# A change to a kernel

A Trainium2 kernel in raw Bass. Each change is traced through the code before it is run; then its result is given, and at the end why.

## The inputs

From the reference program:

~~~python
D_MODEL = 1024
BATCH = 1
SEQ = 512
DEPTH = 1
CONV_WIDTH = D_MODEL
CONV_TAPS = 3
POOL_WIDTH = D_MODEL
POOL_WINDOWS = (2, 4, 8, 16)
N_POOL_GROUPS = len(POOL_WINDOWS)
POOL_GROUP = POOL_WIDTH // N_POOL_GROUPS
N_BRANCHES = 2
IN_COLS = 3 * CONV_WIDTH + POOL_WIDTH + N_BRANCHES * D_MODEL
PEER_HEADS = 8
N_KEYS = 128
N_EXPERTS = N_KEYS * N_KEYS
PEER_TOPK = 16
QUERY_DIM = 256
HALF_QUERY = QUERY_DIM // 2
TOKEN_CHUNK = 128
EPS = 1e-6
kernel_name = "hybrid_shortconv_pool_peer_block"
_drawn_inputs = setup_inputs
def setup_inputs(seed: int = 0) -> dict:
    key = jax.random.key(seed)
    ks = jax.random.split(key, 18)
    f32 = jnp.float32
    L, D = DEPTH, D_MODEL
    nrm = lambda k, shape, sc: (jax.random.normal(k, shape, f32) * sc)
    return {
        "x": jax.random.normal(ks[0], (BATCH, SEQ, D), f32),
        "norm_mix_g": 1.0 + nrm(ks[1], (L, D), 0.02),
        "w_in": nrm(ks[2], (L, D, IN_COLS), D ** -0.5),
        "conv_w": nrm(ks[3], (L, CONV_TAPS, CONV_WIDTH), CONV_TAPS ** -0.5),
        "w_conv_out": nrm(ks[4], (L, CONV_WIDTH, D), CONV_WIDTH ** -0.5),
        "pool_w": nrm(ks[5], (L, N_POOL_GROUPS, POOL_GROUP, POOL_GROUP), POOL_GROUP ** -0.5),
        "pool_scale": 1.0 + nrm(ks[6], (L, POOL_WIDTH), 0.02),
        "w_pool_out": nrm(ks[7], (L, POOL_WIDTH, D), POOL_WIDTH ** -0.5),
        "w_out": nrm(ks[8], (L, D, D), D ** -0.5),
        "norm_ffn_g": 1.0 + nrm(ks[9], (L, D), 0.02),
        "w_query": nrm(ks[10], (L, D, PEER_HEADS * QUERY_DIM), D ** -0.5),
        "sub_keys": nrm(ks[11], (L, PEER_HEADS, 2, N_KEYS, HALF_QUERY), HALF_QUERY ** -0.5),
        "expert_u": nrm(ks[12], (L, N_EXPERTS, D), D ** -0.5),
        "expert_v": nrm(ks[13], (L, N_EXPERTS, D), 0.5),
        "norm_final_g": 1.0 + nrm(ks[14], (D,), 0.02),
    }
def setup_inputs(seed=0):
    import zlib
    import numpy as np
    out = dict(_drawn_inputs(seed))
    spreads = {}
    factors = {}
    for name, (base, spread) in spreads.items():
        noise = np.random.default_rng([zlib.crc32(name.encode()), seed]).standard_normal(out[name].shape)
        drawn = base * np.exp(spread * noise) if base else spread * noise
        out[name] = __import__('jax').numpy.asarray(drawn.astype(out[name].dtype))
    for name, factor in factors.items():
        out[name] = (out[name] * factor).astype(out[name].dtype)
    return out
~~~

## The kernel

This version passes the check below. Parts that the changes do not touch are left out, as marked.

~~~python
from contextlib import ExitStack
import numpy as np
import concourse.bass as bass
import concourse.mybir as mybir
F32, F32R, U32 = mybir.dt.float32, mybir.dt.float32r, mybir.dt.uint32
BF16 = mybir.dt.bfloat16
ALU, ACT, AX = mybir.AluOpType, mybir.ActivationFunctionType, mybir.AxisListType
P = 128
T = 512
D = 1024
NB = D // P
TAPS = 3
WINDOWS = (2, 4, 8, 16)
PAD = max(WINDOWS)
HEADS = 8
TOPK = 16
KEYS = 128
HALVES = 2 * HEADS
CHUNKS = T // P
EPS = 1e-6
X_PARTS = 4
RAW_GROUPS = 2
WARM_PRODUCTS = 24
HALF = D // 2
SLOTS = 4
LOWEST = -3.4028234663852886e38
N_IN, N_POOL = 4 * NB, len(WINDOWS)
AT_POOL = N_IN
AT_GATE = AT_POOL + N_POOL
AT_OUT = AT_GATE + 4 * NB
AT_QUERY = AT_OUT + NB
AT_U = AT_QUERY + HALVES
AT_V = AT_U + KEYS
N_TILES = AT_V + KEYS
GT = P
DT = T - GT
DENSE = slice(GT, T)
PAIRS = HEADS * TOPK
ROW_SLOTS = 4
TOP_A, LOW_B = 4, 4
WIDE = TOP_A * TOPK
CANDS = WIDE + (TOPK - TOP_A) * LOW_B
PAIRS_OF_HEADS = HEADS // 2
TOPK_STEPS = CHUNKS * PAIRS_OF_HEADS - 4
ONEHOT_AT = TOPK_STEPS + 3
ROUND = 2
TOKENS_PER_ROUND = 64
ROUNDS = DT // TOKENS_PER_ROUND
PLAIN_AT = ONEHOT_AT + ROUND * ROUNDS
U_STEPS = KEYS // SLOTS
TOKENS_PER_GROUP = 4
GROUPS_PER_ROUND = TOKENS_PER_ROUND // TOKENS_PER_GROUP
MASKED = 16
MASKS_PER_ROUND = TOKENS_PER_ROUND // MASKED
GATE_PARTS = 3
DOTS_TOPK = 3
DOTS_BEFORE = (1, 1, 1, 1, 1, 1, 1, 2, 1, 1, 1, 1)
DOTS_ROUND = (1, 1, 1, 1, 1, 1, 1, 2)
DOTS_PLAIN = (2, 2, 1, 2)
ROWS_V = (DOTS_TOPK * (TOPK_STEPS // 2 - 1) + sum(DOTS_BEFORE) + ROUNDS * sum(DOTS_ROUND)
          + (U_STEPS - 1 - PLAIN_AT) * sum(DOTS_PLAIN))
KEPT_STEPS = 5
assert U_STEPS - KEPT_STEPS >= PLAIN_AT and KEPT_STEPS == 5
PIECE = 32
N_PIECES = DT // PIECE
BLOCK = 4
E2_BLOCK = BLOCK * SLOTS
G_FIRST = (2 * SLOTS - 1, SLOTS)
USES_GATE = NB
USES_OUT = USES_GATE + NB
USES_QUERY = USES_OUT + NB // SLOTS
USES_U = USES_QUERY + HALVES // SLOTS
USES_V = USES_U + U_STEPS
COL_G_MIX, COL_G_FFN, COL_G_FIN, COL_SCALE, COL_CONV = 0, 8, 16, 24, 32
COL_INV = COL_CONV + TAPS * NB
N_PARAMS = COL_INV + PAD
def g_spans(block):
    first = SLOTS * (BLOCK * block - KEPT_STEPS)
    if first >= 0:
        return ((first, first + E2_BLOCK),)
    if first + E2_BLOCK <= 0:
        return ((first + KEYS, first + KEYS + E2_BLOCK),)
    return ((first + KEYS, KEYS), (0, first + E2_BLOCK))
def g_pieces(block, m):
    first = G_FIRST[min(block, 2) - 1]
    tiles = E2_BLOCK - first
    done = lambda n: -(-N_PIECES * n // tiles) if n > 0 else 0
    return range(done(m - first), done(m - first + 1))
def ds(i, n=1):
    return bass.ds(i, n)
class MemoryMap:
    def __init__(self, nc, at):
        self.nc, self.at = nc, at
    def __call__(self, name, shape, dtype=F32):
        size = (2 if dtype == BF16 else 4) * int(np.prod(shape[1:]))
        tensor = self.nc.alloc_sbuf_tensor_at(name, shape, dtype, offset=self.at)
        self.at += (size + 31) // 32 * 32
        return tensor
class Chain:
    def __init__(self, engine, sem):
        self.engine, self.sem, self.count, self.base = engine, sem, 0, 0
    def enter(self, i, per_pass):
        self.start, self.per_pass, self.count = self.base + self.count, per_pass, 0
        self.base = i * per_pass + self.start
    def leave(self, passes):
        assert self.count == self.per_pass, (self.count, self.per_pass)
        self.base, self.count = self.start + passes * self.per_pass, 0
    def did(self, instruction):
        instruction.then_inc(self.sem, 1)
        self.count += 1
    def wait(self):
        self.engine.wait_ge(self.sem, self.base + self.count)
    def hold(self, carrier):
        self.wait()
        self.engine.sem_inc(carrier, 1)
def build(nc, x_t, params_d, w_in_d, pool_d, gate_d, w_out_d, query_d, keys_d, u_d, v_d, u_rows, out_d,
          act_dram, g_dram):
    ctx = ExitStack()
    with ctx:
        fixed = MemoryMap(nc, (nc.sbuf_base + 31) // 32 * 32)
        h_t = fixed("h_t", [P, NB, T])
# ... lines 122 to 129 left out
        row_stat = fixed("row_stat", [P, T])
        stat = fixed("stat", [P, 5, CHUNKS])
        warm = fixed("warm", [P, 3])
        ones = fixed("ones", [P, P])
# ... lines 134 to 136 left out
        params = fixed("params", [P, N_PARAMS])
# ... lines 138 to 203 left out
        g_in = [region(f"g_in{k}", [P, N_PIECES, E2_BLOCK, PIECE])
                for k, region in enumerate((v_part, MemoryMap(nc, xn_at)))]
        a_f = v_part("a_f", [P, 2, DT])
        a_hi = v_part("a_hi", [P, SLOTS, DT], F32R)
        a_lo = v_part("a_lo", [P, SLOTS, DT], F32R)
        assert v_part.at <= peer.at
        def kept_at(k, b):
            if k == 0:
                return act_in[:, b, :]
            if k == 1:
                if b < 2:
                    return (e1, e2)[b][:].rearrange("p c h r -> p (c h r)")[:, 0:DT]
                return (gate_t, gate_rest)[b - 2][:]
            if k < KEPT_STEPS - 1:
                return kept[:, k - 2, b, :]
            return act_out[:, b, :]
        squares = MemoryMap(nc, xn_at)("squares", [P, NB, T])
        out_sb = MemoryMap(nc, fixed.at)("out_sb", [P, NB, T])
        bank = [ctx.enter_context(nc.psum_tensor(f"bank{b}", [P, T], F32)) for b in range(8)]
        def sem(name):
            return ctx.enter_context(nc.semaphore(name))
# ... lines 225 to 233 left out
        consts = sem("consts")
        squared = sem("squared")
        added = sem("added")
        summed = sem("summed")
        h_ready = sem("h_ready")
        xg_h, xg_l = sem("xg_h"), sem("xg_l")
# ... lines 240 to 255 left out
        masks_ready = sem("masks_ready")
        onehots_used = sem("onehots_used")
        g_copied = sem("g_copied")
        g_stored = [sem(f"g_stored{k}") for k in range(2)]
        act_loaded = [sem(f"act_loaded{b}") for b in range(SLOTS // 2)]
        g_loaded = [sem(f"g_loaded{k}") for k in range(2)]
        af_ready, ah_ready, al_ready = sem("af_ready"), sem("ah_ready"), sem("al_ready")
        acc_done = sem("acc_done")
        h2_ready, out_ready, out_stored = sem("h2_ready"), sem("out_ready"), sem("out_stored")
        x_turned, x_tok_ready = sem("x_turned"), sem("x_tok_ready")
        rows_loaded = [sem(f"rows_loaded{k}") for k in range(ROW_SLOTS)]
        wait_carried = sem("wait_carried")
        experts_ready = sem("experts_ready")
        v_rows_used = sem("v_rows_used")
        rows_used = sem("rows_used")
        dots_gelu = sem("dots_gelu")
        tok_done = sem("tok_done")
        var_ready, root_ready = sem("var_ready"), sem("root_ready")
        diag_ready = sem("diag_ready")
        spread, spread_copied = sem("spread"), sem("spread_copied")
        warmed = sem("warmed")
        held = sem("held")
        dve_step = sem("dve_step")
        block = ctx.enter_context(nc.Block())
        def load_x(engine, k):
            blocks = slice(k * NB // X_PARTS, (k + 1) * NB // X_PARTS)
            engine.dma_start(h_t[:, blocks, :], x_t[:, blocks, :]).then_inc(x_loaded[k], 16)
        @block.sync
        def _(sp):
            def load_raw(source, k, n, slot):
                if not isinstance(n, int) or n >= SLOTS:
                    sp.wait_ge(lo_done, n - SLOTS + 1)
                sp.dma_start(w_raw[:, slot, :], source[ds(k), :, :].rearrange("o p d -> (o p) d")
                             ).then_inc(raw_loaded[slot], 16)
            def load_all(source, first, count, start=0):
                with sp.Fori(start // SLOTS, count // SLOTS) as i:
                    for b in range(SLOTS):
                        load_raw(source, SLOTS * i + b, SLOTS * i + (first + b), b)
            sp.dma_start(params[:], params_d).then_inc(params_loaded, 16)
            for half, loaded in ((0, half_loaded), (1, raw_loaded[0])):
                columns = slice(half * HALF, (half + 1) * HALF)
                sp.dma_start(w_raw[:, 0, columns], w_in_d[0, :, columns]).then_inc(loaded, 16)
            load_x(sp, 2)
            for b in range(1, SLOTS):
                load_raw(w_in_d, b, b, b)
# ... lines 301 to 304 left out
            for k in range(HALVES):
                if k == 2 * SLOTS:
                    sp.wait_ge(job_done, AT_QUERY)
                    sp.dma_start(keys_t[:], keys_d).then_inc(keys_loaded, 16)
                load_raw(query_d, k, AT_QUERY + k, k % SLOTS)
            def load_g(block, piece):
                at = 0
                for begin, end in g_spans(block):
                    sp.dma_start(g_in[block % 2][:, piece, at:at + end - begin, :], g_dram[:, piece, begin:end, :]
                                 ).then_inc(g_loaded[block % 2], 16)
                    at += end - begin
            load_all(u_d, AT_U, KEYS - N_PIECES)
            for k in range(2):
                sp.wait_ge(g_stored[k], 16 * N_PIECES // 2)
            for piece in range(N_PIECES):
                e2 = KEYS - N_PIECES + piece
                load_raw(u_d, e2, AT_U + e2, e2 % SLOTS)
                load_g(0, piece)
            def load_v_group(g):
                e2 = SLOTS * (g - KEPT_STEPS) % KEYS
                for b in range(SLOTS):
                    load_raw(v_d, e2 + b, SLOTS * g + (AT_V + b), b)
                    if b % 2 == 1 and g >= KEPT_STEPS:
                        sp.wait_ge(af_ready, b + 1 if g == KEPT_STEPS else SLOTS * (g - 1) + b + 1)
                        sp.wait_ge(act_stored[b // 2], 16 * (g - KEPT_STEPS + 1))
                        sp.dma_start(act_in[:, b - 1:b + 1, :].rearrange("p b t -> p (b t)"), act_dram[(e2 + b) // 2]
                                     ).then_inc(act_loaded[b // 2], 16)
                    block, m = g // BLOCK + 1, SLOTS * (g % BLOCK) + b
                    if block < U_STEPS // BLOCK:
                        if block == 1 and m == G_FIRST[0]:
                            sp.wait_ge(job_done, AT_V)
                        elif block > 1 and m == G_FIRST[1]:
                            sp.wait_ge(af_ready, E2_BLOCK * (block - 1))
                        for piece in g_pieces(block, m):
                            load_g(block, piece)
            for g in range(U_STEPS):
                load_v_group(g)
            for j in range(NB):
                sp.wait_ge(out_ready, j + 1)
                sp.dma_start(out_d[:, j, :], out_sb[:, j, :]).then_inc(out_stored, 16)
            sp.wait_ge(out_stored, 16 * NB)
        @block.gpsimd
        def _(pool):
            pool.memset(ones[:], 1.0).then_inc(consts, 1)
            pool.memset(z_pad[:, 0:TAPS - 1], 0.0).then_inc(consts, 1)
            pool.memset(p_pad[:, 0:PAD], 0.0).then_inc(consts, 1)
            pool.memset(ident[:], 0.0).then_inc(consts, 1)
            pool.iota(iota_place[:], pattern=[[1, TOPK], [0, TOPK]], base=0, channel_multiplier=0,
                      allow_small_or_imprecise_dtypes=True).then_inc(consts, 1)
            pool.iota(iota_key[:], pattern=[[1, KEYS], [0, 2]], base=0, channel_multiplier=0,
                      allow_small_or_imprecise_dtypes=True).then_inc(consts, 1)
            pool.wait_ge(consts, 6)
            pool.affine_select(out=ident[:], in_=ident[:], compare_op=ALU.not_equal, fill=1.0, base=0,
                               pattern=[[-1, P]], channel_multiplier=1).then_inc(consts, 1)
            def gather(table, r, slot):
                pool.indirect_dma_start(out=rows[:, slot, :], out_offset=None,
                                        in_=table.rearrange("a p d -> (a p) d"),
                                        in_offset=bass.IndirectOffsetOnAxis(ap=expert[:, r:r + 1], axis=0)
                                        ).then_inc(rows_loaded[slot], 16)
            pool.wait_ge(experts_ready, 1)
            pool.wait_ge(x_turned, 2)
            for r in range(PAIRS):
                if r >= ROW_SLOTS:
                    pool.wait_ge(rows_used, r - ROW_SLOTS + 1)
                pool.sem_inc(wait_carried, 1)
                gather(u_rows, r, r % ROW_SLOTS)
            for r in range(PAIRS):
                if r < ROW_SLOTS:
                    pool.wait_ge(rows_used, PAIRS - ROW_SLOTS + r + 1)
                else:
                    pool.wait_ge(v_rows_used, r - ROW_SLOTS + 1)
                pool.sem_inc(wait_carried, 1)
                gather(v_d, r, r % ROW_SLOTS)
        @block.scalar
        def _(act):
            def load_root_table(count):
                act.activation(warm[:, count - 1:count], ones[:, 0:1], ACT.Sqrt).then_inc(warmed, 1)
            def root(count):
                act.wait_ge(var_ready, count)
                act.activation(stat[:, 1, :], stat[:, 0, :], ACT.Sqrt).then_inc(root_ready, 1)
            def split_weight(n, slot, times):
                act.wait_ge(raw_loaded[slot], 16 * times)
                if not isinstance(n, int) or n >= SLOTS:
                    act.wait_ge(job_done, n - SLOTS + 1)
                act.activation(w_hi[:, slot, :], w_raw[:, slot, :], ACT.Copy).then_inc(hi_done, 1)
            load_x(act, 0)
            load_x(act, 1)
            load_x(act, 3)
            def square_x(j):
                act.activation(squares[:, j, :], h_t[:, j, :], ACT.Square).then_inc(squared, 1)
            act.wait_ge(consts, 1)
            load_root_table(1)
            act.wait_ge(params_loaded, 16)
            for j in range(NB):
                if j % (NB // X_PARTS) == 0:
                    act.wait_ge(x_loaded[j * X_PARTS // NB], 16)
                act.activation(xg_hi[j], h_t[:, j, :], ACT.Copy,
                               scale=params[:, COL_G_MIX + j:COL_G_MIX + j + 1]).then_inc(xg_h, 1)
                if j == 0:
                    act.wait_ge(half_loaded, 16)
                    act.activation(w_hi[:, 0, 0:HALF], w_raw[:, 0, 0:HALF], ACT.Copy).then_inc(half_hi, 1)
                if j == 1:
                    act.wait_ge(raw_loaded[0], 16)
                    act.activation(w_hi[:, 0, HALF:], w_raw[:, 0, HALF:], ACT.Copy).then_inc(hi_done, 1)
                    square_x(0)
                    square_x(1)
# ... lines 411 to 415 left out
            split_weight(3, 3, 1)
            act.wait_ge(spread, 1)
            act.activation(row_stat[:], bank[5][:], ACT.Copy).then_inc(spread_copied, 1)
            def norm_block(j):
                act.wait_ge(xn_f, j + 1)
                act.activation(xn_hi[:, j, :], scratch[:, j % 2, :], ACT.Copy).then_inc(xn_h, 1)
            def pool_hi(i):
                act.wait_ge(pf_ready, i + 1)
                act.activation(mix_hi[:, ds(i), :].rearrange("p o t -> p (o t)"), pool_f[:], ACT.Copy
                               ).then_inc(ph_ready, 1)
            def u_high(i):
                act.wait_ge(uf_ready, i + 1)
                act.activation(u_hi[:, ds(i), :].rearrange("p o t -> p (o t)"), u_f[:], ACT.Copy).then_inc(uh_ready, 1)
            for i in range(RAW_GROUPS):
                split_weight(SLOTS * i + 4, 0, i + 2)
# ... lines 431 to 439 left out
            with act.Fori(RAW_GROUPS, NB) as i:
                act.wait_ge(job_done, SLOTS * i + 1)
                act.activation(p_pad[:, PAD:], bank[0][:], ACT.Copy).then_inc(p_copied, 1)
                split_weight(SLOTS * i + 4, 0, i + 2)
                act.wait_ge(job_done, SLOTS * i + 2)
                act.activation(c_sb[:], bank[1][:], ACT.Copy).then_inc(c_copied, 1)
                split_weight(SLOTS * i + 5, 1, i + 2)
                pool_hi(i)
# ... lines 448 to 450 left out
            for g in range(N_POOL):
                act.wait_ge(job_done, AT_POOL + g + 1)
                for jo in range(2):
                    j = 2 * g + jo
                    act.activation(mix_hi[:, j, :], bank[4 + 2 * (g % 2) + jo][:], ACT.Copy,
                                   scale=params[:, COL_SCALE + j:COL_SCALE + j + 1]).then_inc(mh_ready, 1)
                split_weight(AT_GATE + g, g, NB + 2)
            with act.Fori(0, NB) as i:
# ... lines 459 to 464 left out
                act.wait_ge(gf_ready, i + 1)
                act.activation(merged_hi[:, ds(i), :], scratch[:, 0, :], ACT.Copy).then_inc(gh_ready, 1)
            load_root_table(2)
            with act.Fori(0, NB // SLOTS) as i:
                for b in range(SLOTS):
                    split_weight(SLOTS * i + (AT_OUT + SLOTS + b), b, i + (2 * NB + 3))
                    act.wait_ge(h_ready, SLOTS * i + (b + 1))
                    act.activation(scratch[:, b % 2, :], h_t[:, ds(SLOTS * i + b), :], ACT.Square).then_inc(squared, 1)
                    act.activation(xn_hi[:, ds(SLOTS * i + b), :], h_t[:, ds(SLOTS * i + b), :], ACT.Copy,
                                   scale=params[:, ds(SLOTS * i + (COL_G_FFN + b))]).then_inc(xg_h, 1)
            def copy_scores(i, b):
                act.wait_ge(scored, SLOTS * i + (b + 1))
                act.activation(scores[:, :, ds(SLOTS * i + b), :].rearrange("p c o n -> p c (o n)"),
                               bank[4 + b][:].rearrange("p (c n) -> p c n", c=CHUNKS),
                               ACT.Copy).then_inc(scores_ready, 1)
            def query_tile(i, b):
                act.wait_ge(job_done, SLOTS * i + (AT_QUERY + b + 1))
                act.activation(q_sb[:, b, :], bank[b][:], ACT.Copy).then_inc(q_ready, 1)
                split_weight(SLOTS * i + (AT_QUERY + SLOTS + b), b, i + (AT_QUERY // SLOTS + 2))
                if b >= 1:
                    copy_scores(i, b - 1)
            query_tile(0, 0)
            root(2)
            query_tile(0, 1)
            act.wait_ge(spread, 2)
            act.activation(row_stat[:], bank[6][:], ACT.Copy).then_inc(spread_copied, 1)
            query_tile(0, 2)
            query_tile(0, 3)
# ... lines 493 to 499 left out
            for j in range(NB):
# ... lines 501 to 503 left out
                else:
                    act.wait_ge(job_done, AT_QUERY + HALVES)
                act.activation(xn_hi[:, j, :], xn_full[:, j, :], ACT.Copy).then_inc(xn_h, 1)
            query_tile(HALVES // SLOTS - 1, SLOTS - 1)
            copy_scores(HALVES // SLOTS - 1, SLOTS - 1)
            for k in range(2):
                act.wait_ge(x_turned, k + 1)
                act.activation(x_tok[:, k * T:(k + 1) * T], bank[4 + k][:], ACT.Copy).then_inc(x_tok_ready, 1)
            def gelu_tile(step, b):
                act.wait_ge(job_done, SLOTS * step + (AT_U + b + 1))
# ... lines 514 to 528 left out
            def copy_g(s, q):
                k, t = q // 8, TOKENS_PER_GROUP * (q % 8)
                if q % 8 == 0 and (not isinstance(s, int) or s > 0):
                    act.wait_ge(g_stored[k], 16 * s)
                act.wait_ge(onehots_used, GROUPS_PER_ROUND * s + (SLOTS + q + 1))
                act.activation(g_sb[:, k, :, t:t + TOKENS_PER_GROUP].rearrange("p e t -> p t e"),
                               bank[4 + q % SLOTS][:].rearrange("p (t e) -> p t e", e=KEYS),
                               ACT.Copy).then_inc(g_copied, 1)
            def store_g(s, k):
                act.wait_ge(g_copied, GROUPS_PER_ROUND * s + (SLOTS + 8 * (k + 1)))
                act.dma_start(g_dram[:, ds(2 * s + k), :, :].rearrange("p o e t -> p (o e) t"),
                              g_sb[:, k, :, :]).then_inc(g_stored[k], 16)
            def g_round(s):
                for b in range(ROUND * SLOTS):
                    gelu_tile(ROUND * s + (ONEHOT_AT + b // SLOTS), b % SLOTS)
                    for q in (2 * b, 2 * b + 1):
                        copy_g(s, q)
                    if b % SLOTS == SLOTS - 1:
                        store_g(s, b // SLOTS)
# ... lines 548 to 555 left out
            for c in range(CHUNKS):
                act.activation(best[:, c, :, :], best[:, c, :, :], ACT.Exp, scale=stat[:, 3, c:c + 1]
                               ).then_inc(exp_ready, 1)
            for b in range(SLOTS // 2, SLOTS):
# ... lines 560 to 562 left out
            for b in range(SLOTS // 2):
                gelu_tile(TOPK_STEPS + 2, b)
            for k, turned_to in enumerate((e1_b[:], e2_b[:], gate_t[:])):
                act.wait_ge(turned, k + 1)
                act.activation(turned_to, bank[4 + k][:, 0:DT], ACT.Copy).then_inc(turned_copied, 1)
            act.activation(gate_b[:, 0, :], bank[6][:, 0:DT], ACT.Copy).then_inc(turned_copied, 1)
            act.wait_ge(turned_copied, 4)
            act.sem_inc(g_copied, SLOTS)
# ... lines 571 to 579 left out
            def split_a(m, b):
                act.wait_ge(af_ready, m + 1)
                act.activation(a_hi[:, b, :], a_f[:, b % 2, :], ACT.Copy).then_inc(ah_ready, 1)
            for b in range(SLOTS):
                gelu_tile(U_STEPS - 1, b)
                split_a(b, b)
            def v_group(g):
                for b in range(SLOTS):
                    split_weight(SLOTS * g + (AT_V + b), b, g + (AT_V // SLOTS + 1))
                    split_a(SLOTS * g + b, b)
            gelu_dots_at = (SLOTS + PAIRS - ROWS_V) // SLOTS
            for g in range(1, gelu_dots_at + 1):
                v_group(g)
            act.wait_ge(rows_used, PAIRS)
            act.activation(dots[:], dots[:], ACT.Gelu).then_inc(dots_gelu, 1)
            with act.Fori(gelu_dots_at + 1, U_STEPS) as g:
                v_group(g)
            load_root_table(3)
            for j in range(NB):
                act.wait_ge(h2_ready, j + 1)
                act.activation(squares[:, j, :], h_t[:, j, :], ACT.Square).then_inc(squared, 1)
            root(3)
        @block.tensor
        def _(pe):
            def k_block(tensor, slot, k):
                return tensor[:, slot, k * P:(k + 1) * P]
            def tile_product(n, b, uses, act_hi, act_lo, parts=None, base=0, tokens=slice(0, T), used=None,
                             halves=False):
                if halves:
                    pe.wait_ge(half_lo, 1)
                else:
                    pe.wait_ge(lo_done, n + 1)
                pe.wait_ge(bank_free[b], uses)
                for k in range(NB):
                    if halves and k == NB // 2:
                        pe.wait_ge(lo_done, n + 1)
                    if parts is not None:
                        pe.wait_ge(parts, base + k + 1)
                    hi, lo = k_block(w_hi, b, k), k_block(w_lo, b, k)
                    out = bank[b][:, tokens]
                    x_hi, x_lo = (x[k] if isinstance(x, list) else x[:, k, tokens] for x in (act_hi, act_lo))
                    pe.matmul(out, hi, x_hi, start=k == 0, stop=False)
                    pe.matmul(out, hi, x_lo, start=False, stop=False)
                    last = pe.matmul(out, lo, x_hi, start=False, stop=k == NB - 1)
                    if used is not None and k < NB - 1:
                        last.then_inc(used, 1)
                last.then_inc(job_done, 1)
            def sum_squares(to, source, j):
                for c in range(CHUNKS):
                    last = pe.matmul(bank[to][:, c * NB + j:c * NB + j + 1], source[:, c * P:(c + 1) * P],
                                     ones[:, 0:1], start=True, stop=True)
                last.then_inc(summed, 1)
            def spread_inverse(to, count):
                pe.wait_ge(diag_ready, count)
                pe.matmul(bank[to][:], ones[:], row_stat[:], start=True, stop=True).then_inc(spread, 1)
            pe.wait_ge(consts, 1)
            for _ in range(WARM_PRODUCTS):
                pe.matmul(bank[6][:, 0:P], ones[:], ones[:], start=True, stop=True)
            for n in range(SLOTS * RAW_GROUPS):
                tile_product(n, n % SLOTS, n // SLOTS + 1, xg_hi, xg_lo, xg_l if n == 0 else None, halves=n == 0)
                if n == 1:
                    pe.wait_ge(added, 1)
                    sum_squares(4, squares[:, 0, :], 0)
                if n == 2:
                    spread_inverse(5, 1)
            with pe.Fori(RAW_GROUPS, NB) as i:
                for b in range(SLOTS):
# ... lines 647 to 661 left out
            with pe.Fori(0, NB) as i:
                for b, (a_h, a_l) in enumerate(((xn_hi, xn_lo), (xn_hi, xn_lo), (u_hi, u_lo), (mix_hi, mix_lo))):
                    if b == 2:
                        pe.wait_ge(ul_ready, NB)
# ... lines 666 to 671 left out
            def score(i, b):
                pe.wait_ge(q_ready, SLOTS * i + (b + 1))
                for c in range(CHUNKS):
                    last = pe.matmul(bank[4 + b][:, c * KEYS:(c + 1) * KEYS], q_sb[:, b, c * P:(c + 1) * P],
                                     keys_t[:, ds(SLOTS * i + b), :].rearrange("p o n -> p (o n)"),
                                     start=True, stop=True)
                last.then_inc(scored, 1)
            def query_tile(i, b, parts=None, used=None):
                tile_product(SLOTS * i + (AT_QUERY + b), b, i + (USES_QUERY + 1), xn_hi, xn_lo, parts, NB, used=used)
# ... lines 681 to 689 left out
            query_tile(0, 3)
            pe.wait_ge(spread_copied, 2)
            score(0, 2)
            score(0, 3)
# ... lines 694 to 712 left out
            def u_tile(step, b, parts=None):
                tile_product(SLOTS * step + (AT_U + b), b, step + (USES_U + 1), xn_hi, xn_lo, parts, NB, tokens=DENSE)
# ... lines 715 to 722 left out
            pe.wait_ge(gates_ready, 1)
            for k, tensor in enumerate((e1, e2, best)):
                for c in range(1, CHUNKS):
                    last = pe.transpose(bank[4 + k][:, (c - 1) * P:c * P],
# ... lines 727 to 749 left out
            def v_ready(g, b):
                pe.wait_ge(lo_done, SLOTS * g + (AT_V + b + 1))
                pe.wait_ge(al_ready, SLOTS * g + (b + 1))
            def v_block(b, j, first=False, final=False):
                hi, lo = k_block(w_hi, b, j), k_block(w_lo, b, j)
                out = bank[j][:, DENSE]
                pe.matmul(out, hi, a_hi[:, b, :], start=first, stop=False)
                pe.matmul(out, hi, a_lo[:, b, :], start=False, stop=False)
                return pe.matmul(out, lo, a_hi[:, b, :], start=False, stop=final)
            def v_tile(g, b, first=False):
                v_ready(g, b)
                for j in range(NB):
                    if first and j < SLOTS:
                        pe.wait_ge(bank_free[j], USES_V + 1)
                    last = v_block(b, j, first=first)
                last.then_inc(job_done, 1)
            pe.wait_ge(g_copied, SLOTS + DT // TOKENS_PER_GROUP)
            for b in range(SLOTS):
                v_tile(0, b, first=b == 0)
            with pe.Fori(1, U_STEPS - 1) as g:
                for b in range(SLOTS):
                    v_tile(g, b)
            for b in range(SLOTS // 2):
                v_tile(U_STEPS - 1, b)
            pe.wait_ge(tok_done, 1)
            for b in range(SLOTS // 2, SLOTS):
                v_ready(U_STEPS - 1, b)
            for j in range(NB):
                for b in range(SLOTS // 2, SLOTS):
                    v_block(b, j, final=b == SLOTS - 1)
                pe.transpose(bank[j][:, 0:GT], out_tok[:, j * P:(j + 1) * P], ident[:]).then_inc(acc_done, 1)
            for j in range(NB // 2):
                pe.wait_ge(added, 1 + j + 1)
                sum_squares(0, squares[:, 2 * j, :], j)
            spread_inverse(1, 3)
        @block.vector
        def _(dve):
            chain = Chain(dve, dve_step)
            norms = [0]
            def split_weight(n, slot):
                dve.wait_ge(hi_done, n + 1)
                dve.tensor_tensor(w_lo[:, slot, :], w_raw[:, slot, :], w_hi[:, slot, :].bitcast(F32),
                                  ALU.subtract).then_inc(lo_done, 1)
            def inverse_rms(sums, columns):
                norms[0] += 1
                var, rt, y, t, total = (stat[:, k, :] for k in range(5))
                sums = sums[:, 0:CHUNKS * NB].rearrange("p (c j) -> p c j", j=NB)[:, :, 0:columns]
                chain.did(dve.tensor_reduce(total, sums, AX.X, ALU.add))
                chain.wait()
                dve.tensor_scalar(var, total, 1.0 / D, EPS, ALU.mult, ALU.add).then_inc(var_ready, 1)
                dve.wait_ge(root_ready, norms[0])
                chain.did(dve.reciprocal(y, rt))
                chain.wait()
                chain.did(dve.tensor_tensor(t, y, y, ALU.mult))
                chain.wait()
                chain.did(dve.tensor_tensor(t, t, var, ALU.mult))
                chain.wait()
                chain.did(dve.tensor_scalar(t, t, -0.5, 1.5, ALU.mult, ALU.add))
                chain.wait()
                chain.did(dve.tensor_tensor(t, y, t, ALU.mult))
                chain.wait()
                diagonal = [P, CHUNKS, P]
                dve.tensor_tensor(row_stat[:].rearrange("p (c t) -> p c t", c=CHUNKS),
                                  ident[:].unsqueeze(1).broadcast_to(diagonal),
                                  t.unsqueeze(2).broadcast_to(diagonal), ALU.mult).then_inc(diag_ready, 1)
            def norm_full(base, gain_col, j):
                if j >= 2:
                    dve.wait_ge(xn_l, base + j - 1)
                dve.scalar_tensor_tensor(scratch[:, j % 2, :], h_t[:, j, :],
                                         params[:, gain_col + j:gain_col + j + 1], bank[5][:],
                                         ALU.mult, ALU.mult).then_inc(xn_f, 1)
            def norm_low(base, j):
                dve.wait_ge(xn_h, base + j + 1)
                dve.tensor_tensor(xn_lo[:, j, :], scratch[:, j % 2, :], xn_hi[:, j, :].bitcast(F32),
                                  ALU.subtract).then_inc(xn_l, 1)
            for b in range(SLOTS):
                dve.sem_inc(bank_free[b], 1)
            dve.wait_ge(params_loaded, 16)
            for j in range(NB):
                dve.wait_ge(xg_h, j + 1)
                dve.scalar_tensor_tensor(xg_lo[j], h_t[:, j, :], params[:, COL_G_MIX + j:COL_G_MIX + j + 1],
                                         xg_hi[j].bitcast(F32), ALU.mult, ALU.subtract).then_inc(xg_l, 1)
                if j == 0:
# ... lines 833 to 835 left out
                if j == 1:
                    dve.wait_ge(hi_done, 1)
                    dve.tensor_tensor(w_lo[:, 0, HALF:], w_raw[:, 0, HALF:], w_hi[:, 0, HALF:].bitcast(F32),
                                      ALU.subtract).then_inc(lo_done, 1)
                    dve.wait_ge(squared, 2)
                    chain.did(dve.tensor_tensor(squares[:, 0, :], squares[:, 0, :], squares[:, 1, :], ALU.add))
            split_weight(1, 1)
            for j in range(2, NB):
                dve.wait_ge(squared, j + 1)
                chain.wait()
                add = dve.tensor_tensor(squares[:, 0, :], squares[:, 0, :], squares[:, j, :], ALU.add)
                if j < NB - 1:
                    chain.did(add)
                else:
                    add.then_inc(added, 1)
            split_weight(2, 2)
            dve.wait_ge(consts, 7)
            dve.wait_ge(summed, 1)
            inverse_rms(bank[4], 1)
            split_weight(3, 3)
            dve.wait_ge(spread_copied, 1)
            def pool_block(i, window):
                dve.wait_ge(p_copied, i + 1)
                dve.sem_inc(bank_free[0], 1)
                source, width, side = p_pad[:], 1, 0
                while width < window:
                    begin = 2 * width - 1
                    chain.did(dve.tensor_tensor(sums[:, side, begin:], source[:, begin:],
                                                source[:, begin - width:PAD + T - width], ALU.add))
                    chain.wait()
                    source, width, side = sums[:, side, :], 2 * width, 1 - side
                chain.did(dve.tensor_tensor(edge[:, 0:window], source[:, PAD:PAD + window],
                                            params[:, COL_INV:COL_INV + window], ALU.mult))
                chain.did(dve.scalar_tensor_tensor(pool_f[:], source[:, PAD:], 1.0 / window, p_pad[:, PAD:],
                                                   ALU.mult, ALU.subtract))
# ... lines 871 to 873 left out
            def pool_low(i):
                dve.wait_ge(ph_ready, i + 1)
                dve.tensor_tensor(mix_lo[:, ds(i), :].rearrange("p o t -> p (o t)"), pool_f[:],
                                  mix_hi[:, ds(i), :].rearrange("p o t -> p (o t)").bitcast(F32), ALU.subtract
                                  ).then_inc(pl_ready, 1)
            def conv_block(i, raw=False):
                tap = lambda k: params[:, ds(TAPS * i + (COL_CONV + k))]
                dve.wait_ge(c_copied, i + 1)
                dve.sem_inc(bank_free[1], 1)
# ... lines 883 to 900 left out
            def conv_low(i):
                split_weight(SLOTS * i + 7, 3)
                dve.wait_ge(uh_ready, i + 1)
                dve.sem_inc(bank_free[3], 1)
                dve.tensor_tensor(u_lo[:, ds(i), :].rearrange("p o t -> p (o t)"), u_f[:],
                                  u_hi[:, ds(i), :].rearrange("p o t -> p (o t)").bitcast(F32), ALU.subtract
                                  ).then_inc(ul_ready, 1)
            def in_block(i, window):
                pool_block(i, window)
                split_weight(SLOTS * i + 4, 0)
                pool_low(i)
                split_weight(SLOTS * i + 5, 1)
                conv_block(i)
                conv_low(i)
            def scaled_p(i):
                dve.wait_ge(job_done, SLOTS * i + 1)
                dve.tensor_tensor(p_pad[:, PAD:], bank[0][:], row_stat[:], ALU.mult).then_inc(p_copied, 1)
            def scaled_c(i):
                dve.wait_ge(job_done, SLOTS * i + 2)
                dve.tensor_tensor(c_sb[:], bank[1][:], norm_sq[:], ALU.mult).then_inc(c_copied, 1)
# ... lines 921 to 968 left out
            with dve.Fori(0, NB) as i:
# ... lines 970 to 974 left out
                for b, sig in ((2, sig_a), (3, sig_b)):
# ... lines 976 to 979 left out
                    dve.sem_inc(bank_free[b], 1)
                dve.tensor_tensor(scratch[:, 0, :], sig_a[:], sig_b[:], ALU.add).then_inc(gf_ready, 1)
                dve.wait_ge(gh_ready, i + 1)
                dve.tensor_tensor(merged_lo[:, ds(i), :], scratch[:, 0, :], merged_hi[:, ds(i), :].bitcast(F32),
# ... lines 984 to 986 left out
            with dve.Fori(0, NB // SLOTS) as i:
                chain.enter(i, SLOTS)
                for b in range(SLOTS):
                    block_j = h_t[:, ds(SLOTS * i + b), :].rearrange("p o t -> p (o t)")
                    dve.wait_ge(job_done, SLOTS * i + (AT_OUT + b + 1))
                    dve.tensor_tensor(block_j, bank[b][:], block_j, ALU.add).then_inc(h_ready, 1)
                    split_weight(SLOTS * i + (AT_OUT + SLOTS + b), b)
                    dve.wait_ge(squared, SLOTS * i + (NB + b + 1))
                    dve.sem_inc(bank_free[b], 1)
                    chain.wait()
# ... lines 997 to 1004 left out
            dve.sem_inc(h_ready, 1)
            dve.wait_ge(summed, 2)
            inverse_rms(bank[7], 1)
            def u_split(step, b):
                dve.wait_ge(act_ready, SLOTS * step + (b + 1))
                dve.sem_inc(bank_free[b], 1)
                split_weight(SLOTS * step + (AT_U + SLOTS + b), b)
# ... lines 1012 to 1088 left out
            def q_split(i, b):
                dve.wait_ge(q_ready, SLOTS * i + b + 1)
                dve.sem_inc(bank_free[b], 1)
                split_weight(AT_QUERY + SLOTS * (i + 1) + b, b)
            q_split(0, 0)
            q_split(0, 1)
            dve.wait_ge(spread_copied, 2)
            for j in range(NB):
                dve.scalar_tensor_tensor(xn_full[:, j, :], h_t[:, j, :], params[:, COL_G_FFN + j:COL_G_FFN + j + 1],
                                         row_stat[:], ALU.mult, ALU.mult).then_inc(xn_f, 1)
                if j == 1 or j == 5:
                    q_split(0, 2 + j // 4)
            def last_x():
                for j in range(NB):
                    dve.wait_ge(xn_h, NB + j + 1)
                    dve.tensor_tensor(xn_lo[:, j, :], xn_full[:, j, :], xn_hi[:, j, :].bitcast(F32), ALU.subtract
                                      ).then_inc(xn_l, 1)
            def of(split, step):
                return [lambda b=b: split(step, b) for b in range(SLOTS)]
            def dot(r, slot, times):
                dve.wait_ge(rows_loaded[slot], 16 * times)
                dve.scalar_tensor_tensor(rows[:, slot, :], rows[:, slot, :], 1.0, x_tok[:], ALU.mult, ALU.mult,
                                         accum_out=dots[:, ds(r)]).then_inc(rows_used, 1)
            def u_dots(first, count):
                for r in range(first, first + count):
                    dot(r, r % ROW_SLOTS, r // ROW_SLOTS + 1)
# ... lines 1115 to 1151 left out
            def before_masks(n):
                first = rows_done + sum(DOTS_BEFORE[:n])
                u_split(TOPK_STEPS + n // SLOTS, n % SLOTS)
                u_dots(first, DOTS_BEFORE[n])
# ... lines 1156 to 1164 left out
            def mask_keys(n, tokens, buffer):
                shape = [P, MASKED // 2, KEYS, 2]
                keys = iota_key[:].unsqueeze(1).broadcast_to(shape)
                at = lambda tensor: tensor[:, tokens].rearrange("p (s x) -> p s x", x=2).unsqueeze(2).broadcast_to(shape)
                dve.tensor_tensor(masks[buffer][:, GATE_PARTS], keys, at(e2_b), ALU.is_equal).then_inc(keys_masked, 1)
                dve.tensor_tensor(masks[buffer][:, 0], keys, at(e1_b), ALU.is_equal)
            def mask_gates(n, tokens, buffer):
                shape = [P, MASKED // 2, KEYS, 2]
                dve.wait_ge(keys_masked, n + 1)
                for k in range(GATE_PARTS):
                    gates = gate_b[:, k, tokens].rearrange("p (s x) -> p s x", x=2).unsqueeze(2).broadcast_to(shape)
                    last = dve.tensor_tensor(masks[buffer][:, 1 + k], masks[buffer][:, GATE_PARTS], gates, ALU.mult)
                last.then_inc(masks_ready, 1)
            def dve_round(s):
                for b in range(ROUND * SLOTS):
                    n = MASKS_PER_ROUND * s + b // 2 + 1
                    if n < DT // MASKED:
                        tokens = slice(MASKED * n, MASKED * (n + 1))
                        if b % 2 == 0:
                            dve.wait_ge(onehots_used, SLOTS * n)
                            mask_keys(n, tokens, n % 2)
                        else:
                            mask_gates(n, tokens, n % 2)
                    u_split(ROUND * s + (ONEHOT_AT + b // SLOTS), b % SLOTS)
                    u_dots(rows_done + sum(DOTS_ROUND[:b]), DOTS_ROUND[b])
# ... lines 1190 to 1229 left out
            def mask_lo(m, b):
                dve.wait_ge(ah_ready, m + 1)
                dve.tensor_tensor(a_lo[:, b, :], a_f[:, b % 2, :], a_hi[:, b, :].bitcast(F32), ALU.subtract
                                  ).then_inc(al_ready, 1)
# ... lines 1234 to 1237 left out
            def v_row(r, slot, times):
                dve.wait_ge(rows_loaded[slot], 16 * times)
                if r > 0:
                    dve.wait_ge(v_rows_used, r)
                dve.scalar_tensor_tensor(out_tok[:], rows[:, slot, :], dots[:, ds(r)], out_tok[:], ALU.mult, ALU.add
                                         ).then_inc(v_rows_used, 1)
            def v_split(g, b):
                mask_a(g, b)
                split_weight(SLOTS * g + (AT_V + b), b)
                mask_lo(SLOTS * g + b, b)
# ... lines 1248 to 1253 left out
                    u_dots(ROWS_V + m - SLOTS, 1)
                if m == first_row - 1:
                    chain.did(dve.memset(out_tok[:], 0.0))
                    dve.wait_ge(dots_gelu, 1)
                    chain.did(dve.tensor_tensor(dots[:], dots[:], flat(best), ALU.mult))
                    chain.wait()
                while m >= first_row and v_done < min(PAIRS, -(-PAIRS * (m - first_row + 1) // (KEYS - 1 - first_row))):
                    v_row(v_done, v_done % ROW_SLOTS, (PAIRS + v_done) // ROW_SLOTS + 1)
                    v_done += 1
            assert v_done == PAIRS
            dve.wait_ge(v_rows_used, PAIRS)
            dve.sem_inc(tok_done, 1)
            def add_pair(j):
                dve.wait_ge(squared, 2 * NB + 2 * j + 2)
                dve.tensor_tensor(squares[:, 2 * j, :], squares[:, 2 * j, :], squares[:, 2 * j + 1, :],
                                  ALU.add).then_inc(added, 1)
            for j in range(NB):
                dve.wait_ge(acc_done, j + 1)
                dve.tensor_tensor(h_t[:, j, :], bank[j][:], h_t[:, j, :], ALU.add).then_inc(h2_ready, 1)
                if j >= 3 and j % 2 == 1:
                    add_pair((j - 3) // 2)
            add_pair(NB // 2 - 1)
            dve.wait_ge(summed, 2 + NB // 2)
            inverse_rms(bank[0], NB // 2)
            dve.wait_ge(spread, 3)
            for j in range(NB):
                dve.scalar_tensor_tensor(out_sb[:, j, :], h_t[:, j, :],
                                         params[:, COL_G_FIN + j:COL_G_FIN + j + 1], bank[1][:],
                                         ALU.mult, ALU.mult).then_inc(out_ready, 1)
def tiles(w):
    return w.reshape(NB, P, -1, P).transpose(2, 1, 0, 3).reshape(-1, P, D)
def per_channel(v):
    return v.reshape(NB, P).T
def kernel(x, norm_mix_g, w_in, conv_w, w_conv_out, pool_w, pool_scale, w_pool_out, w_out, norm_ffn_g,
           w_query, sub_keys, expert_u, expert_v, norm_final_g):
    import concourse.bacc as bacc
    from concourse.bass_utils import run_bass_kernel_spmd
    a = {k: np.asarray(v) for k, v in locals().items() if k not in ("bacc", "run_bass_kernel_spmd")}
    w = tiles(a["w_in"][0]).reshape(6, NB, P, D)
    by_block = lambda *parts: np.stack(parts, 1).reshape(-1, P, D)
    inv_count = np.broadcast_to(1.0 / np.arange(1, PAD + 1, dtype=np.float32), (P, PAD)).astype(np.float32)
    conv_cols = a["conv_w"][0].reshape(TAPS, NB, P).transpose(2, 1, 0).reshape(P, NB * TAPS)
    pool_tiles = a["pool_w"][0].reshape(N_POOL, 2, P, 2 * P).transpose(0, 2, 1, 3).reshape(N_POOL, P, 4 * P)
    arrays = {
        "x_t": a["x"][0].T.reshape(NB, P, T).transpose(1, 0, 2),
        "params": np.concatenate([per_channel(a["norm_mix_g"][0]), per_channel(a["norm_ffn_g"][0]),
                                  per_channel(a["norm_final_g"]), per_channel(a["pool_scale"][0]),
                                  conv_cols, inv_count], 1),
        "w_in": by_block(w[3], w[1], w[2], w[0]),
        "pool": np.concatenate([pool_tiles, np.zeros_like(pool_tiles)], 2),
        "gate": by_block(w[4], w[5], tiles(a["w_conv_out"][0]), tiles(a["w_pool_out"][0])),
        "w_out": tiles(a["w_out"][0]),
# ... lines 1306 to 1313 left out
    aps = [nc.dram_tensor(k, v.shape, F32, kind="ExternalInput").ap() for k, v in arrays.items()]
    out = nc.dram_tensor("out", (P, NB, T), F32, kind="ExternalOutput").ap()
    act_dram = nc.dram_tensor("act_dram", (KEYS // 2, P, 2 * DT), F32, kind="Internal").ap()
    g_dram = nc.dram_tensor("g_dram", (P, N_PIECES, KEYS, PIECE), F32, kind="Internal").ap()
# ... lines 1318 to 1321 left out
~~~

## The check

Each version is built for the chip and then run in the instruction-level simulator with its race detector on. The run must end, and the outputs must be finite and agree with the reference within bounds. A version can fail by a data race, a semaphore race, a deadlock, NaN or inf, wrong values, a read of memory that it has not written, or a refusal by the build. The simulator fills memory that was never written with NaN and refuses most reads of bytes that still belong to an earlier tile. The race detector takes semaphore waits and drains, with what follows from them, as order. Queue order serves between TensorE's matmuls and transposes, except in the row-tile case below; on another engine it does not order a compute instruction's write after an earlier compute instruction's read, whatever the distance. It also counts as data races, when nothing orders them, two engines on one PSUM bank and 32-partition quadrant, reads included; two matmuls from different row tiles of one tiling mode into one bank and quadrant; and two Pool instructions in which different Q7 cores both read or both write the same 16 partitions, the cores being counted from each operand's start partition. A wait on an engine's compute instruction covers its earlier compute instructions. Most reads of SBUF or PSUM bytes last written under another tensor's name are refused, padding included.

## Change 1, to the kernel above

~~~diff
--- before.py
+++ after.py
@@ -22,6 +22,9 @@
 RAW_GROUPS = 2
 WARM_PRODUCTS = 24
 HALF = D // 2
+LAST_PRODUCTS = 8
+FINAL_SUMS = NB // 2 + 1
+BY_POOL = (2, 5)
 SLOTS = 4
 LOWEST = -3.4028234663852886e38
 N_IN, N_POOL = 4 * NB, len(WINDOWS)
@@ -274,6 +277,7 @@
         diag_ready = sem("diag_ready")
         spread, spread_copied = sem("spread"), sem("spread_copied")
         warmed = sem("warmed")
+        gained, pool_ready = sem("gained"), sem("pool_ready")
         held = sem("held")
         dve_step = sem("dve_step")
         block = ctx.enter_context(nc.Block())
@@ -339,8 +343,8 @@
                             load_g(block, piece)
             for g in range(U_STEPS):
                 load_v_group(g)
-            for j in range(NB):
-                sp.wait_ge(out_ready, j + 1)
+            for k, j in enumerate(j for j in range(NB) if j not in BY_POOL):
+                sp.wait_ge(out_ready, k + 1)
                 sp.dma_start(out_d[:, j, :], out_sb[:, j, :]).then_inc(out_stored, 16)
             sp.wait_ge(out_stored, 16 * NB)
         @block.gpsimd
@@ -375,6 +379,10 @@
                     pool.wait_ge(v_rows_used, r - ROW_SLOTS + 1)
                 pool.sem_inc(wait_carried, 1)
                 gather(v_d, r, r % ROW_SLOTS)
+            pool.wait_ge(spread_copied, 3)
+            for k, j in enumerate(BY_POOL):
+                pool.wait_ge(gained, k + 1)
+                pool.tensor_tensor(out_sb[:, j, :], squares[:, 2 * k, :], row_stat[:], ALU.mult).then_inc(pool_ready, 1)
         @block.scalar
         def _(act):
             def load_root_table(count):
@@ -598,7 +606,16 @@
             for j in range(NB):
                 act.wait_ge(h2_ready, j + 1)
                 act.activation(squares[:, j, :], h_t[:, j, :], ACT.Square).then_inc(squared, 1)
+            for k, j in enumerate(BY_POOL):
+                act.wait_ge(summed, 2 + k + 1)
+                act.activation(squares[:, 2 * k, :], h_t[:, j, :], ACT.Copy,
+                               scale=params[:, COL_G_FIN + j:COL_G_FIN + j + 1]).then_inc(gained, 1)
             root(3)
+            act.wait_ge(spread, 4)
+            act.activation(row_stat[:], bank[3][:], ACT.Copy).then_inc(spread_copied, 1)
+            for k, j in enumerate(BY_POOL):
+                act.wait_ge(pool_ready, k + 1)
+                act.dma_start(out_d[:, j, :], out_sb[:, j, :]).then_inc(out_stored, 16)
         @block.tensor
         def _(pe):
             def k_block(tensor, slot, k):
@@ -778,10 +795,16 @@
                 for b in range(SLOTS // 2, SLOTS):
                     v_block(b, j, final=b == SLOTS - 1)
                 pe.transpose(bank[j][:, 0:GT], out_tok[:, j * P:(j + 1) * P], ident[:]).then_inc(acc_done, 1)
-            for j in range(NB // 2):
+            for j in range(NB // 2 - 1):
                 pe.wait_ge(added, 1 + j + 1)
                 sum_squares(0, squares[:, 2 * j, :], j)
+            for j in (NB - 2, NB - 1):
+                pe.wait_ge(squared, 2 * NB + j + 1)
+                sum_squares(0, squares[:, j, :], j - NB // 2 + 1)
+            for _ in range(LAST_PRODUCTS):
+                pe.matmul(bank[2][:, 0:P], ones[:], ones[:], start=True, stop=True)
             spread_inverse(1, 3)
+            spread_inverse(3, 3)
         @block.vector
         def _(dve):
             chain = Chain(dve, dve_step)
@@ -800,13 +823,11 @@
                 dve.wait_ge(root_ready, norms[0])
                 chain.did(dve.reciprocal(y, rt))
                 chain.wait()
-                chain.did(dve.tensor_tensor(t, y, y, ALU.mult))
+                chain.did(dve.scalar_tensor_tensor(t, y, -0.5, y, ALU.mult, ALU.mult))
                 chain.wait()
                 chain.did(dve.tensor_tensor(t, t, var, ALU.mult))
                 chain.wait()
-                chain.did(dve.tensor_scalar(t, t, -0.5, 1.5, ALU.mult, ALU.add))
-                chain.wait()
-                chain.did(dve.tensor_tensor(t, y, t, ALU.mult))
+                chain.did(dve.scalar_tensor_tensor(t, t, 1.5, y, ALU.add, ALU.mult))
                 chain.wait()
                 diagonal = [P, CHUNKS, P]
                 dve.tensor_tensor(row_stat[:].rearrange("p (c t) -> p c t", c=CHUNKS),
@@ -1272,11 +1293,10 @@
                 dve.tensor_tensor(h_t[:, j, :], bank[j][:], h_t[:, j, :], ALU.add).then_inc(h2_ready, 1)
                 if j >= 3 and j % 2 == 1:
                     add_pair((j - 3) // 2)
-            add_pair(NB // 2 - 1)
-            dve.wait_ge(summed, 2 + NB // 2)
-            inverse_rms(bank[0], NB // 2)
+            dve.wait_ge(summed, 2 + FINAL_SUMS)
+            inverse_rms(bank[0], FINAL_SUMS)
             dve.wait_ge(spread, 3)
-            for j in range(NB):
+            for j in (j for j in range(NB) if j not in BY_POOL):
                 dve.scalar_tensor_tensor(out_sb[:, j, :], h_t[:, j, :],
                                          params[:, COL_G_FIN + j:COL_G_FIN + j + 1], bank[1][:],
                                          ALU.mult, ALU.mult).then_inc(out_ready, 1)
~~~

### Trace

1. Hunks in order.
 - Constants: LAST_PRODUCTS = 8, FINAL_SUMS = NB//2 + 1 = 5, BY_POOL = (2, 5).
 - Two semaphores, `gained` and `pool_ready`.
 - SP tail: stores only the six blocks 0, 1, 3, 4, 6, 7. It still waits for `out_stored` 16*NB = 128.
 - Pool tail: waits, then two multiplies, squares × row_stat into out_sb blocks 2 and 5.
 - ACT tail: two scaled copies into squares[:, 0] and squares[:, 2], then `root(3)`, a copy of bank 3 into row_stat, and two stores.
 - PE tail: three paired sums, two single sums (blocks 6, 7), eight dummy products in bank 2, and spreads into banks 1 and 3.
 - `inverse_rms`: four vector steps after the reciprocal become three.
 - DVE tail: the last `add_pair` is removed, the sum count becomes 5, and six output blocks are written.

2. `inverse_rms` values. Before: t = y·y, t·var, −0.5t + 1.5, y·t. Now `scalar_tensor_tensor(t, y, -0.5, y, mult, mult)` gives −0.5y², the next step multiplies by var, and `scalar_tensor_tensor(t, t, 1.5, y, add, mult)` gives (t + 1.5)·y. This is the same Newton step. The operand order matches `dot`, which passes `rows, 1.0, x_tok, mult, mult`. Each of the rewritten steps still has `chain.did`, and a `chain.wait()` stands before each consumer; the Trainium skill's Vector page says the pipeline drain does not make a same-engine read safe.

3. Does one fewer `chain.did` break a count? `Chain.wait` uses `self.base + self.count`, and `enter` takes `self.base + self.count` as its start. The printed `inverse_rms` calls stand outside the Fori bodies, so no `per_pass` assertion sees them. No printed line on another engine waits on `dve_step`. The count adjusts itself.

4. Pair sums. The DVE loop runs `add_pair((j - 3) // 2)` at j = 3, 5, 7, giving pairs 0, 1, 2. `added` goes from 1 to 2, 3, 4. PE runs j = 0, 1, 2 and waits 2, 3, 4. The removed call was pair 3, whose wait was `squared` 24. PE now takes blocks 6 and 7 itself, waiting `squared` 2*8 + 6 + 1 = 23 and 24. ACT reaches 24 after its eighth square, so both waits are met and both cover the bytes read.

5. Columns. `sum_squares(0, squares[:, j, :], j - NB // 2 + 1)` gives column 3 for j = 6 and column 4 for j = 7; the pairs fill 0, 1, 2. `inverse_rms(bank[0], 5)` reads columns 0:5 of each group of 8. All five per chunk are written with start=True, and no column accumulates, so cleared bits in the bank lose nothing. `summed` was 2, and five increments make 7, which equals 2 + FINAL_SUMS.

6. Bank 0 conflict? PE writes it from `added` ≥ 2, which follows the DVE's j = 3 addition and therefore its read of bank 0 at j = 0. Later DVE additions read banks 4 to 7. DVE reads bank 0 again only after `summed` 7. Ordered.

7. Dummy products in bank 2. DVE read bank 2 at j = 2, increment 3 of `h2_ready`. PE gets there after `squared` 24, which ACT increments only after `h2_ready` 8. No later reader of bank 2 exists in the printed tail. Safe.

8. Spreads. Both calls wait `diag_ready` 3, reached by the third `inverse_rms`. `spread` goes 2 → 3 (bank 1) → 4 (bank 3). DVE reads bank 1 after 3 while PE writes bank 3, a different bank. DVE's old read of bank 3 belongs to the loop finished before. ACT reads bank 3 after `spread` 4.

9. Is row_stat overwritten while a matmul still reads it? ACT writes it after `act.wait_ge(spread, 4)`, which is on the second matmul and so covers the first. The DVE diagonal write precedes both through `diag_ready`. DVE's final loop reads bank[1], not row_stat. Only Pool reads row_stat afterwards, behind `spread_copied` 3; the earlier printed copies gave 1 and 2.

10. Are squares[:, 0] and squares[:, 2] rewritten too early? For k = 0 ACT waits `summed` 3, which is the sum of block 0 after pair 0's addition. For k = 1 it waits `summed` 4, the sum of block 2 after pair 1. The DVE additions that read and wrote them come before through `added` and PE. Neither is read by sums 2, 6 or 7, which use blocks 4, 6 and 7. ACT reads h_t 2 and 5 after `h2_ready` 8. This closes at the two `summed` waits.

11. Pool products. k = 0: `gained` 1, out_sb[:, 2] = squares[:, 0]·row_stat, and squares[:, 0] holds h_t[2]·gain 2. k = 1: `gained` 2, out_sb[:, 5] = squares[:, 2]·row_stat. All operands are F32 in SBUF with shape [128, 512], so the rule that GpSimd has no PSUM access is kept. Both instructions start at partition 0, so each core keeps its own partitions.

12. Could DVE's out_sb writes overwrite squares while Pool reads it? out_sb starts at `fixed.at`; squares starts at `xn_at`, whose defining line is left out. Previously squares was dead by then, so this lifetime is new. squares is also the place of `g_in[1]`, which must stand beside v_part, and the name suggests the xn area among fixed tensors, below `fixed.at`. The printed lines show no overlap, though they do not exclude one. It remains the riskiest unseen point.

13. Other aliases under out_sb. Pool waits `spread_copied` 3, which follows `spread` 4, `diag_ready` 3 and so the DVE's tail up to its diagonal write. That order includes everything DVE's own writes waited for. Pool's blocks 2 and 5 are disjoint from DVE's six.

14. Stores. `out_ready` reaches 6, and SP waits 1 to 6 with the same filtered order 0, 1, 3, 4, 6, 7 on both sides. ACT stores blocks 2 and 5 after `pool_ready` 1 and 2. `out_stored` receives 6·16 + 2·16 = 128, and SP's only wait is the full total, so no partial mixture of increments meets it.

15. Deadlock? ACT: `summed` 3 and 4 need DVE pairs 0 and 1, which need squares ACT has already made. `root(3)` comes next; DVE reaches `var_ready` after `summed` 7, needing only squares. PE then waits `diag_ready`, DVE waits `spread` 3, ACT `spread` 4, Pool `gained` and `spread_copied`, ACT `pool_ready`. The chain has no cycle. Pool's gathers are finished on its queue before, needing `v_rows_used` only up to PAIRS − ROW_SLOTS.

16. Weighing. No printed line gives a fault: counts, columns, banks and the rewritten arithmetic agree. The riskiest new access is Pool's read of squares and row_stat, closed by the waits on `gained`, `spread_copied` 3 and, upstream, `spread` 4; the remaining doubt is the unseen `xn_at`. The forecast is that the version passes.

Verdict before the run: it passes the check (chance of passing: 88 in 100).

### Result

The version passed the check. It also gave the right result on a Trainium2 chip.

## Why change 1 passed

A near version failed with a data race:

~~~text
PsumBankConflict: PSUM bank conflict (core 0): Activation READ(bank1) and the earlier DVE READ(bank1) both use PSUM bank 1, partitions 0-31, and nothing orders them: the earlier instruction is DVE instruction #1881 and engine Activation is only synchronized with DVE instructions through #1875.
[cut]
~~~

From that version to this one:

~~~diff
--- before.py
+++ after.py
@@ -612,6 +612,6 @@
                                scale=params[:, COL_G_FIN + j:COL_G_FIN + j + 1]).then_inc(gained, 1)
             root(3)
-            act.wait_ge(spread, 3)
-            act.activation(row_stat[:], bank[1][:], ACT.Copy).then_inc(spread_copied, 1)
+            act.wait_ge(spread, 4)
+            act.activation(row_stat[:], bank[3][:], ACT.Copy).then_inc(spread_copied, 1)
             for k, j in enumerate(BY_POOL):
                 act.wait_ge(pool_ready, k + 1)
@@ -805,4 +805,5 @@
                 pe.matmul(bank[2][:, 0:P], ones[:], ones[:], start=True, stop=True)
             spread_inverse(1, 3)
+            spread_inverse(3, 3)
         @block.vector
         def _(dve):
~~~

The change gives the final row scale a second reader: ACT must copy it into `row_stat`, because `pool.tensor_tensor(out_sb[:, j, :], squares[:, 2 * k, :], row_stat[:], ALU.mult)` cannot read PSUM. DVE meanwhile reads the same scale from `bank[1][:]` in its six output blocks. The line that keeps this right is the added `spread_inverse(3, 3)`, with `act.wait_ge(spread, 4)` and the copy from `bank[3][:]`: each reader has its own bank.

The near version had `act.wait_ge(spread, 3)` and the copy from `bank[1][:]`. Both engines wait for the same matmul and nothing orders one against the other, so the message reports Activation READ(bank1) against DVE READ(bank1), instruction #1881, with Activation synchronized only through DVE #1875. The DVE instruction is likely one of the output products.

The rule is in the Trainium skill's PSUM page and in the check: two engines on one bank and quadrant at once collide, reads against reads included. The wait of 4 also orders ACT's overwrite of `row_stat` after the second matmul has read it. The reused `squares` blocks are held by ACT's waits on `summed` 3 and 4, and Pool's reads by `gained` and `spread_copied` 3.

The trace in hindsight. The forecast was right. Step 8 decided it: DVE reads bank 1, ACT reads bank 3. It noted "a different bank" for PE's write against DVE's read; the read against read that the near version fails on follows from the same lines, but is not spelled out. Steps 9 and 10 close the `row_stat` and `squares` lifetimes. Recounted: `summed` 2 + 5 = 7, `out_stored` 6·16 + 2·16 = 128, `added` 2 to 4, `squared` 23 and 24 all hold.

Step 12 rested on the left-out definition of `xn_at` and a guess from a name; the pass settles that doubt for the simulator, and the right chip result agrees. Steps 3 and 9 spoke only for printed lines.

To carry over. When a change gives a PSUM result a second reading engine, check that the two reads are ordered or lie in different banks or quadrants, since two unordered reads also collide.
